# A change to a kernel

A Trainium2 kernel in raw Bass. Each change is traced through the code before it is run; then its result is given, and at the end why.

## The inputs

From the reference program:

~~~python
D_MODEL = 1024
BATCH = 1
SEQ = 256
DEPTH = 2
D_FF = 2816
RET_HEADS = 4
RET_QK_DIM = 128
RET_V_DIM = 128
RET_CHUNK = 128
MLA_HEADS = 8
MLA_NOPE = 64
MLA_ROPE = 32
MLA_V = 64
Q_LORA = 256
KV_LORA = 128
Q_BLOCK = 128
ROPE_THETA = 10000.0
EPS = 1e-6
RET_Q_W = RET_HEADS * RET_QK_DIM
RET_V_W = RET_HEADS * RET_V_DIM
IN_SPLITS = [RET_Q_W, RET_Q_W, RET_V_W, RET_V_W, Q_LORA, KV_LORA, MLA_ROPE]
IN_WIDTH = sum(IN_SPLITS)
IN_OFFSETS = list(np.cumsum(IN_SPLITS)[:-1])
MIX_WIDTH = RET_HEADS * RET_V_DIM + MLA_HEADS * MLA_V
DEPTH_2 = 1
GRID_W = 64
ATTN_HEADS = 8
ATTN_KV_HEADS = 2
GQA_GROUP = ATTN_HEADS // ATTN_KV_HEADS
HEAD_DIM = 64
ROPE_AXIS_DIM = HEAD_DIM // 2
HGRN_HEADS = 4
HGRN_DK = 128
HGRN_DV = 128
HGRN_CHUNK = 32
HGRN_SCALE = HGRN_DK ** -0.5
N_GROUPS = 4
EXPERTS_PER_GROUP = 8
N_EXPERTS = N_GROUPS * EXPERTS_PER_GROUP
TOP_K = 2
D_EXPERT = 512
ATTN_Q_W = ATTN_HEADS * HEAD_DIM
ATTN_KV_W = ATTN_KV_HEADS * HEAD_DIM
HGRN_K_W = HGRN_HEADS * HGRN_DK
def setup_inputs(seed=0):
    out = dict(first_inputs(seed))
    for name, value in second_inputs(seed + 1).items():
        if name != "x":
            out[name + "_2"] = value
    return out
def setup_inputs(seed=0):
    import zlib
    import numpy as np
    out = dict(_drawn_inputs(seed))
    spreads = {}
    factors = {'ret_head_norm': 3.318,
     'q_lat_norm': 7.483,
     'kv_lat_norm': 6.282,
     'qn_nope': 5.081,
     'qn_rope': 8.0,
     'kn_nope': 8.0,
     'kn_rope': 8.0,
     'g_mix_2': 3.902,
     'q_norm_2': 8.0,
     'k_norm_2': 8.0,
     'hgrn_norm_2': 18.97,
     'lb_fwd_2': 3.49,
     'lb_bwd_2': 3.903,
     'b_router_group_2': 30.456,
     'b_router_expert_2': 64.0,
     'g_ffn_2': 8.0,
     'w_router_group_2': 3.465,
     'w_router_expert_2': 3.402,
     'w_exp_gate_2': 3.228,
     'w_exp_up_2': 3.019,
     'w_exp_down_2': 3.013}
    for name, (base, spread) in spreads.items():
        noise = np.random.default_rng([zlib.crc32(name.encode()), seed]).standard_normal(out[name].shape)
        drawn = base * np.exp(spread * noise) if base else spread * noise
        out[name] = __import__('jax').numpy.asarray(drawn.astype(out[name].dtype))
    for name, factor in factors.items():
        out[name] = (out[name] * factor).astype(out[name].dtype)
    return out
~~~

## The kernel

This version passes the check below. Parts that the changes do not touch are left out, as marked.

~~~python
import math
from contextlib import ExitStack
import numpy as np
import concourse.bass as bass
from concourse import mybir
ACT = mybir.ActivationFunctionType
ALU = mybir.AluOpType
F32 = mybir.dt.float32
F32R = mybir.dt.float32r
I32 = mybir.dt.int32
AX = mybir.AxisListType.X
P = 128
D = 1024
S = 256
T = S // P
KC = D // P
# ... lines 17 to 25 left out
RH, RD = 4, 128
MH, NOPE, ROPE = 8, 64, 32
QD = NOPE + ROPE
LAT = 384
NF = RD // 2 + ROPE // 2
MLA_SCALE = QD ** -0.5
AH, AKV, AD = 8, 2, 64
GH, GD, GC = 4, 128, 32
# ... lines 34 to 44 left out
def constants():
    lg = np.log(1.0 - 2.0 ** (-5.0 - np.arange(RH, dtype=np.float64)))
    m, c = np.arange(P)[:, None, None], np.arange(S)[None, None, :]
    rel = (c - m).astype(np.float64)
    decay = np.where(rel >= 0, np.exp(np.maximum(rel, 0) * lg[None, :, None]), 0.0) * RD ** -0.5
    keep = np.where(np.arange(P)[:, None] >= np.arange(P)[None, :], 0.0, -1e30)
    mask = np.concatenate([keep, np.zeros((P, P)), keep], axis=1)
    inv = [1.0 / (np.float32(10000.0) ** (np.arange(0, d, 2, dtype=np.float32) / np.float32(d))) for d in (RD, ROPE)]
    freq = np.broadcast_to(np.concatenate(inv).astype(np.float32), (P, NF))
    ids = [np.repeat(np.arange(S // 64), 64), np.tile(np.arange(64), S // 64)]
    fr = np.float32(10000.0) ** (-np.arange(0, AD // 2, 2, dtype=np.float32) / np.float32(AD // 2))
    angle = np.concatenate([i.astype(np.float32)[:, None] * fr for i in ids], axis=1)
    axial = np.stack([np.cos(angle), np.sin(angle)]).reshape(2, T, P, AD // 2).transpose(2, 0, 1, 3)
# ... lines 58 to 66 left out
    before = np.triu(np.ones((P, P)), 1)
# ... lines 68 to 73 left out
def program(nc, a, out, stages):
    with ExitStack() as ctx:
        def sb(name, shape, dt=F32):
            return ctx.enter_context(nc.sbuf_tensor(name, shape, dt))
        def sem(name):
            return ctx.enter_context(nc.semaphore(name))
        base = (nc.sbuf_base + 31) // 32 * 32
        KB = 1024
        def at(name, shape, kb, dt=F32):
            return nc.alloc_sbuf_tensor_at(name, shape, dt, offset=base + int(kb * KB))
        raw = at("raw", [P, 2, 3, 2 * HALF], 0)
        whi = at("whi", [P, SLOTS, HALF], 48, F32R)
        wlo = at("wlo", [P, SLOTS, HALF], 72, F32R)
        x = at("x", [P, T, D], 96)
        xn = at("xn", [P, T, D], 104)
        hhi = at("hhi", [P, KC, S], 112, F32R)
        hlo = at("hlo", [P, KC, S], 120, F32R)
        gain = at("gain", [P, D], 128)
        gr = at("gr", [P, 2, S], 128)
        rb = at("rb", [P, T, P], 130)
# ... lines 94 to 99 stand in the diff
        act_hi = at("act_hi", [P, 2, S], 138, F32R)
        act_lo = at("act_lo", [P, 2, S], 140, F32R)
        y = at("y", [P, T, D], 142)
        qkT = at("qkT", [P, 2, RH, S], 150)
        rows = at("rows", [P, 2, T, RH * RD], 158)
        v = at("v", [P, T, RH * RD], 166)
        gg = at("gg", [P, T, RH * RD], 170)
        scT = at("scT", [P, RH, 3 * P], 174)
        lat_hi = at("lat_hi", [P, 3, S], 180, F32R)
        lat_lo = at("lat_lo", [P, 3, S], 183, F32R)
        q = at("q", [P, T, MH * QD], 186)
        kvs = at("kvs", [P, T, MH * P], 132)
        b4 = at("b4", [P, T, CB], 104)
        latn = at("latn", [P, T, LAT], 107.5)
        krn = at("krn", [P, T, ROPE], 110.5)
        krt = at("krt", [P, T, ROPE], 110.75)
        tmp = at("tmp", [P, T, RH * RD], 142)
        sq = at("sq", [P, T, 2 * LAT], 158)
        sqq = at("sqq", [P, T, MH * QD], 104)
        sqk = at("sqk", [P, T, MH * NOPE], 120)
        kf = at("kf", [P, T, MH * QD], 174)
        qrt = at("qrt", [P, T, MH * ROPE], 124)
# ... lines 122 to 136 left out
        g_v = at("g_v", [P, T, GH * GD], 172)
        g_ksr = [at(f"g_ksr{d}", [P, T, GH * GD], 176 + 4 * d) for d in range(2)]
        g_aT = [at(f"g_aT{d}", [P, T, GH * P], 184 + 4 * d) for d in range(2)]
        NST = 3
        state = at("state", [P, NST, GH * GD], 104)
        reach = at("reach", [P, 2, P], 110, I32)
        g_64 = at("g_64", [P, 2, AD], 128)
        aqkv = at("aqkv", [P, T, 768], 192.5)
        axial = at("axial", [P, 2, T, AD // 2], 198.5)
        g_hn = at("g_hn", [P, GD], 199)
        g_g = at("g_g", [P, T, GH * GD], 199.5)
# ... lines 148 to 153 left out
        aT_q = at("aT_q", [P, AH, S], 148)
        aT_k = at("aT_k", [P, AKV, S], 156)
# ... lines 156 to 158 left out
        yy = at("yy", [P, T, D], 104)
        gate = [at(f"gate{c}", [P, T, 512], 132 + 4 * c) for c in range(4)]
        merged = at("merged", [P, T, D], 176)
        h_sq = at("h_sq", [P, T, 512], 184)
        ident = at("ident", [P, P], 192)
        decay = at("decay", [P, RH, S], 192.5)
        causal = at("causal", [P, 3 * P], 196.5)
        cos_r = at("cos_r", [P, T, RD // 2], 198)
        sin_r = at("sin_r", [P, T, RD // 2], 198.5)
        cos_m = at("cos_m", [P, T, ROPE // 2], 199)
        sin_m = at("sin_m", [P, T, ROPE // 2], 199.125)
        g_ret = at("g_ret", [P, RH * RD], 199.25)
# ... lines 171 to 173 left out
        small = at("small", [P, 6, 64], 203.5)
        expert_gu = [at(f"expert_gu{e}", [P, KC, Q, 2 * P], kb) for e, kb in enumerate((0, 48, 142))]
        expert_dn = [at(f"expert_dn{e}", [P, FK, D], kb + 32) for e, kb in enumerate((0, 48, 142))]
# ... lines 177 to 186 left out
        cum = at("cum", [P, NE + 1], 124.25, I32)
        one = at("one", [P, T, 12], 124.5)
        diag = at("diag", [P, 8, P], 126)
        y_sb = at("y_sb", [P, D // Q], 136)
# ... lines 191 to 205 left out
        pos_i = at("pos_i", [P, T], 205, I32)
        ang = at("ang", [P, T, NF], 142)
        turns = at("turns", [P, T, NF], 143)
        freq = at("freq", [P, NF], 144)
        sums = at("sums", [P, 2, MH, T], 205.25)
        bank = [ctx.enter_context(nc.psum_tensor(f"bank{i}", [P, 512], F32)) for i in range(8)]
        Y = bank[0:4]
        GU = bank[4:6]
        TR = [bank[6], bank[7], bank[4], bank[5]]
        raw_landed = [[sem(f"raw_landed{p}{j}") for j in range(3)] for p in range(2)]
        hi_ready = sem("hi_ready")
        lo_ready = sem("lo_ready")
        split_used = sem("split_used")
        x_loaded = sem("x_loaded")
        consts_loaded = sem("consts_loaded")
# ... lines 221 to 226 stand in the diff
        gr_ready = sem("gr_ready")
        hq_ready = sem("hq_ready")
        x_ready = sem("x_ready")
        squares_ready = sem("squares_ready")
        xn_ready = sem("xn_ready")
        tr_ready = sem("tr_ready")
        hhi_ready = sem("hhi_ready")
        hlo_ready = sem("hlo_ready")
        th_ready = sem("th_ready")
        sg_ready = sem("sg_ready")
        actf_ready = sem("actf_ready")
        acthi_ready = sem("acthi_ready")
        actlo_ready = sem("actlo_ready")
# ... lines 240 to 272 left out
        aqk_ready = sem("aqk_ready")
# ... lines 274 to 355 left out
        plan = []
        b0, m0 = 0, SLOTS - 1
        moe = stages[-1][0] == "moe"
        for st in stages[:-1] if moe else stages:
            nb = {"ffn": BATCH_FFN, "mid": BATCH_MID, "mix2": BATCH_MIX2}[st[0]]
            plan.append((st, b0, m0))
            b0, m0 = b0 + nb, m0 + 6 * nb
        def batches(i):
            return {"ffn": BATCH_FFN, "mid": BATCH_MID, "mix2": BATCH_MIX2}[plan[i][0][0]]
        def halves(d):
            return [(0, GC // 2), (GC // 2, GC)][::-1 if d else 1]
        def layer(st):
            return 0 if st[0] in ("mix2", "moe") else st[1]
        def kind_index(i):
            return sum(plan[k][0][0] == plan[i][0][0] for k in range(i))
        def turned(i, j=0):
            done = sum({"ffn": KC, "mid": KC + 4, "mix2": KC + 8}[plan[k][0][0]] for k in range(i))
# ... lines 373 to 419 left out
        def last_use(i, k):
            st, b, m = plan[i]
            if st[0] != "ffn":
# ... lines 423 to 426 left out
        def landed_view(par, st, job, half):
            r = raw[:, par, job % 3, :]
            if st[0] == "ffn":
# ... lines 430 to 434 left out
        MID_HALF = [n for _, n in mid_jobs(0)]
        MIX2_HALF = [n for _, n in mix2_jobs()] if "w_in_2" in a else None
# ... lines 437 to 445 left out
        def _(sp):
# ... lines 447 to 454 left out
            def ffn_batch(i, par, cols, wait):
                _, l, n = plan[i][0]
                wg, wu, wd = (a[f"ffn{n}_w_{w}"] for w in ("gate", "up", "down"))
                for j in range(3):
# ... lines 459 to 463 left out
                    else:
                        src = wd[l, bass.ds(cols * 2 * P, 2 * P), :].rearrange("(h p) n -> p h n", p=P)
                        dst = raw[:, par, j, :].rearrange("p (h n) -> p h n", n=D)
# ... lines 467 to 477 left out
            for i, (st, b, m) in enumerate(plan):
                before = [None if i == 0 else last_use(i - 1, batches(i - 1) - 2 + k) for k in range(2)]
                if st[0] == "ffn":
# ... lines 481 to 502 left out
            if moe:
# ... lines 504 to 509 left out
                sp.wait_ge(tr_ready, turned(last, 2) + 4)
                expert(2, 2, None)
                sp.wait_ge(x_ready, 4 * last + 4)
                expert(1, 1, None)
                sp.wait_ge(cum_ready, 1)
                with sp.Fori(0, NE // RING - 1) as r:
                    for j in range(RING):
                        expert(r * RING + (RING + j), j, sp.value_load(cum[0:1, bass.ds(r * RING + (j + 1), 1)],
                                                                       min_val=1, max_val=MAXB))
                for e in range(NE // RING * RING, NE):
                    expert(e, e % RING, sp.value_load(cum[0:1, e - RING + 1:e - RING + 2], min_val=1, max_val=MAXB))
            sp.wait_ge(x_ready, 4 * len(stages))
            sp.dma_start(out[0].rearrange("(t p) d -> p t d", p=P), x[:]).then_inc(stored, 16)
            sp.wait_ge(stored, 16)
# ... lines 524 to 535 stand in the diff
                    for d in range(2):
                        nc.gpsimd.memset(g_aT[d][:], 0.0).then_inc(zero_ready, 1)
# ... lines 538 to 543 stand in the diff
                    last_mid = i
                    l = st[1]
                    for dst, src in [
                        (g_ret[:], a["ret_head_norm"][l:l + 1].rearrange("a h d -> a (h d)")),
                        (g_lat[:, 0:S], a["q_lat_norm"][l:l + 1, :]), (g_lat[:, S:LAT], a["kv_lat_norm"][l:l + 1, :]),
                        (g_q[:, 0:NOPE], a["qn_nope"][l:l + 1, :]), (g_q[:, NOPE:QD], a["qn_rope"][l:l + 1, :]),
# ... lines 550 to 559 stand in the diff
                    (b_router[:, 0:NG], a["b_router_group_2"][0:1, :].broadcast_to([P, NG])),
                    (b_router[:, NG:], a["b_router_expert_2"][0:1, :].broadcast_to([P, NE])),
# ... lines 562 to 567 stand in the diff
                act.wait_ge(raw_landed[par][job % 3], value)
                if not (isinstance(m, int) and m < SLOTS):
                    act.wait_ge(split_used, OPEN + m - (SLOTS - 1))
                src = landed_view(par, st, job, half)
                nc.scalar.activation(slot_view(whi, slot, src), src, ACT.Copy).then_inc(hi_ready, inc)
            def norm_columns(i):
                if i == 0:
                    act.wait_ge(gcols_loaded, 16)
                for k in range(KC):
                    act.wait_ge(tr_ready, turned(i) + k // 2 * 2 + 2)
                    nc.scalar.activation(hhi[:, k, :], bank[4 + k // 2][:, (k % 2) * S:(k % 2 + 1) * S], ACT.Identity,
                                         scale=gcols[:, i, k:k + 1]).then_inc(hhi_ready, 1)
            def norm_square(i, t):
                act.wait_ge(x_ready, 4 * i + 2 * t - 2) if i else act.wait_ge(x_loaded, 32)
                nc.scalar.activation(xn[:, t, :], x[:, t, :], ACT.Square,
                                     accum_out=small[:, 0, t:t + 1]).then_inc(squares_ready, 1)
# ... lines 584 to 597 left out
            def ffn(i):
# ... lines 599 to 632 left out
            def mixer(i):
# ... lines 634 to 639 left out
                for t in range(T):
                    nc.scalar.activation(b4[:, t, :], bank[t][:, 0:CB], ACT.Identity, scale=nr[:, 0, t:t + 1]).then_inc(b4_ready, 1)
                for t in range(T):
                    nc.scalar.activation(sq[:, t, 0:CB], bank[t][:, 0:CB], ACT.Square, scale=nr[:, 0, t:t + 1]).then_inc(b4sq_ready, 1)
# ... lines 644 to 651 left out
                for t in range(T):
                    nc.scalar.activation(v[:, t, :], bank[2 + t][:], ACT.Identity, scale=nr[:, 0, t:t + 1]).then_inc(v_ready, 1)
                splits(17)
                act.wait_ge(split_used, OPEN + mid_pos(i, 9, 1) + 1)
                for t in range(T):
                    nc.scalar.activation(gg[:, t, :], bank[t][:], ACT.Tanh, scale=nr[:, 2, t:t + 1]).then_inc(gth_ready, 1)
# ... lines 658 to 681 left out
                for t in range(T):
                    nc.scalar.activation(sqk[:, t, :].rearrange("p (h c) -> p h c", c=NOPE),
                                         kvs[:, t, :].rearrange("p (h c) -> p h c", c=P)[:, :, 0:NOPE],
# ... lines 685 to 693 left out
                for h in range(MH):
                    for t in range(T):
                        w = slice(0, P) if t == 0 else slice(P, 3 * P)
                        nc.scalar.activation(prob[:, h, w], prob[:, h, w], ACT.Exp, scale=MLA_SCALE,
                                             bias=small[:, 2, 2 * h + t:2 * h + t + 1],
# ... lines 699 to 701 left out
            def mixer2(i):
# ... lines 703 to 706 left out
                def decays(d):
                    act.wait_ge(gr_ready, 22 * kinds("ffn") + 4 * d + 4)
# ... lines 709 to 722 left out
                def gates(c):
                    product(15 + 2 * c)
                    for t in range(T):
                        nc.scalar.activation(gate[c][:, t, :], bank[6 + t][:], ACT.Tanh, scale=nr[:, 2, t:t + 1]).then_inc(gate_th_ready, 1)
# ... lines 727 to 748 left out
                for t in range(T):
                    nc.scalar.activation(g_v[:, t, :], bank[4 + t][:], ACT.Identity, scale=nr[:, 0, t:t + 1]).then_inc(v2_ready, 1)
                splits(21)
                product(9)
                for t in range(T):
                    nc.scalar.activation(aqkv[:, t, 0:512], bank[6 + t][:], ACT.Identity, scale=nr[:, 0, t:t + 1]).then_inc(aq2_ready, 1)
# ... lines 755 to 758 left out
                for t in range(T):
                    nc.scalar.activation(aqkv[:, t, 512:768], bank[4 + t][:, 0:S], ACT.Identity, scale=nr[:, 0, t:t + 1]).then_inc(aq2_ready, 1)
# ... lines 761 to 763 left out
                for t in range(T):
                    nc.scalar.activation(g_g[:, t, :], bank[6 + t][:], ACT.Tanh, scale=nr[:, 2, t:t + 1]).then_inc(hgth_ready, 1)
# ... lines 766 to 780 left out
                for g in range(6):
# ... lines 782 to 784 left out
                    dst = aT_q[0:AD, 4 * e:4 * e + 4, t * P:(t + 1) * P] if e < 2 else aT_k[0:AD, :, t * P:(t + 1) * P]
                    nc.scalar.activation(dst, bank[2 + g % 4][0:AD, 0:n * P].rearrange("p (h c) -> p h c", c=P),
# ... lines 787 to 789 left out
                for G in range(AKV):
# ... lines 791 to 793 left out
                    for h in range(4):
                        for t in range(T):
                            c = 8 * G + 2 * h + t
                            nc.scalar.activation(a_pr[:, h, t, :], bank[2 + h][:, t * S:(t + 1) * S], ACT.Exp, scale=AD ** -0.5,
                                                 bias=small[:, 2, c:c + 1],
# ... lines 799 to 803 left out
            def experts(i):
# ... lines 805 to 820 left out
                with act.Fori(0, total) as k:
# ... lines 822 to 824 left out
                    nc.scalar.activation(y_sb[:], bank[5][:, 0:D // Q], ACT.Copy).then_inc(y_copied, 1)
            def sines():
# ... lines 827 to 829 left out
                for (s_, n0, n1) in ((sin_r, 0, RD // 2), (sin_m, RD // 2, NF)):
# ... lines 831 to 833 left out
            for i, (st, b, m) in enumerate(plan):
                if i:
                    norm_square(i, 0)
                norm_columns(i)
                if i == 0:
                    first_splits(0)
                    norm_square(i, 0)
                norm_square(i, 1)
                if i == 0:
                    sines()
                {"ffn": ffn, "mid": mixer, "mix2": mixer2}[st[0]](i)
            if moe:
                for t in range(T):
                    norm_square(len(plan), t)
                experts(len(plan))
# ... lines 849 to 854 stand in the diff
                    step.then_inc(dve_step, 1)
                dve.wait_ge(dve_step, steps[0])
            def split_lo(st, par, job, half, m, slot, inc=1):
                dve.wait_ge(hi_ready, m + 1)
                src = landed_view(par, st, job, half)
                nc.vector.tensor_tensor(slot_view(wlo, slot, src), src,
                                        slot_view(whi, slot, src).bitcast(F32), ALU.subtract).then_inc(lo_ready, inc)
            def first_splits(i):
# ... lines 863 to 876 stand in the diff
                if i == 0:
                    dve.wait_ge(gcols_loaded, 16)
                for k in range(KC):
                    dve.wait_ge(hhi_ready, turned(i) + k // 2 * 2 + 2)
                    nc.vector.scalar_tensor_tensor(hlo[:, k, :], bank[4 + k // 2][:, (k % 2) * S:(k % 2 + 1) * S],
                                                   gcols[:, i, k:k + 1], hhi[:, k, :].bitcast(F32),
# ... lines 883 to 890 stand in the diff
                    for t in range(T):
                        nc.vector.tensor_copy(rb[:, t, :], nr[:, 0, t:t + 1].broadcast_to([P, P])).then_inc(rb_ready, 1)
            def columns(n):
                for g in range(4):
                    t, h = g // 2, g % 2
                    dve.wait_ge(hhi_ready, n + g + 1)
                    nc.vector.tensor_tensor(hlo[:, 4 * h:4 * h + 4, t * P:(t + 1) * P],
                                            TR[g][:].rearrange("p (k c) -> p k c", c=P),
                                            hhi[:, 4 * h:4 * h + 4, t * P:(t + 1) * P].bitcast(F32),
                                            ALU.subtract).then_inc(hlo_ready, 1)
            def update_x(i, scale):
                for t in range(T):
                    dve.wait_ge(y_ready, T * i + t + 1)
                    for h in range(2):
                        by = nr[:, scale, t:t + 1] if isinstance(scale, int) else scale
# ... lines 906 to 908 left out
            def ffn(i):
# ... lines 910 to 951 left out
            def sum_squares(c0, src, n):
                return nc.vector.tensor_reduce(small[:, 0, c0:c0 + n], src, AX, ALU.add)
            def mixer(i):
# ... lines 955 to 957 left out
                def rope(t, o, src, ready):
                    c = cos_r[:, t:t + 1, :].broadcast_to([P, 2 * RH, RD // 2])
                    s_ = sin_r[:, t:t + 1, :].broadcast_to([P, 2 * RH, RD // 2])
                    xx = src.rearrange("p (g d) -> p g d", d=RD // 2)
                    r = rows[:, o, t, :]
                    by = nr[:, 0, t:t + 1]
                    link(nc.vector.scalar_tensor_tensor(r.rearrange("p (g d) -> p g d", d=RD // 2), xx, by, c, ALU.mult, ALU.mult),
                         nc.vector.scalar_tensor_tensor(tmp[:, t, :].rearrange("p (g d) -> p g d", d=RD // 2), xx, by, s_,
                                                        ALU.mult, ALU.mult))
                    r = r.rearrange("p (h s d) -> p h s d", s=2, d=RD // 2)
                    w = tmp[:, t, :].rearrange("p (h s d) -> p h s d", s=2, d=RD // 2)
                    nc.vector.tensor_tensor(r[:, :, 0, :], r[:, :, 0, :], w[:, :, 1, :], ALU.subtract)
                    nc.vector.tensor_tensor(r[:, :, 1, :], r[:, :, 1, :], w[:, :, 0, :], ALU.add).then_inc(ready, 1)
                splits(5)
# ... lines 972 to 980 stand in the diff
                    for o, (c0, c1) in enumerate([(0, S), (S, LAT)]):
                        nc.vector.scalar_tensor_tensor(latn[:, t, c0:c1], b4[:, t, c0:c1],
                                                       r[:, 2 * o + t:2 * o + t + 1], g_lat[:, c0:c1],
                                                       ALU.mult, ALU.mult).then_inc(latn_ready, 1)
                link(*[nc.vector.scalar_tensor_tensor(krn[:, t, :], b4[:, t, LAT:CB], r[:, 4 + t:5 + t],
                                                      g_k[:, NOPE:QD], ALU.mult, ALU.mult) for t in range(T)])
                hr = ROPE // 2
                link(*[nc.vector.tensor_tensor(krt[:, :, k * hr:(k + 1) * hr], krn[:, :, k * hr:(k + 1) * hr], sin_m[:], ALU.mult)
                       for k in range(2)])
                link(*[nc.vector.tensor_tensor(krn[:, :, k * hr:(k + 1) * hr], krn[:, :, k * hr:(k + 1) * hr], cos_m[:], ALU.mult)
                       for k in range(2)])
                link(nc.vector.tensor_tensor(krn[:, :, 0:hr], krn[:, :, 0:hr], krt[:, :, hr:ROPE], ALU.subtract),
                     nc.vector.tensor_tensor(krn[:, :, hr:ROPE], krn[:, :, hr:ROPE], krt[:, :, 0:hr], ALU.add))
# ... lines 994 to 1012 left out
                for t in range(T):
                    nc.vector.scalar_tensor_tensor(gg[:, t, :], gg[:, t, :], nr[:, 2, t:t + 1], g_ret[:],
                                                   ALU.mult, ALU.mult).then_inc(gg_ready, 1)
                splits(21)
                for h in range(RH):
                    dve.wait_ge(rsc_ready, RH * z + h + 1)
                    nc.vector.tensor_tensor(scT[:, h, 0:S], bank[4 + h][:, 0:S], decay[:, h, :], ALU.mult)
                    nc.vector.tensor_tensor(scT[:, h, S:3 * P], bank[4 + h][:, S:3 * P], decay[:, h, 0:P],
                                            ALU.mult).then_inc(scT_ready, 1)
                splits(23)
                qv = q[:].rearrange("p t (h d) -> p (t h) d", d=QD)
                kv_ = kf[:].rearrange("p t (h d) -> p (t h) d", d=QD)
                kn = kvs[:].rearrange("p t (h d) -> p (t h) d", d=P)[:, :, 0:NOPE]
                sqv = sqq[:].rearrange("p t (h d) -> p (t h) d", d=QD)
                def spread(c0, n):
                    return r[:, c0:c0 + 16].rearrange("p (g o) -> p g o", o=1).broadcast_to([P, 16, n])
                def over_heads(g, n):
# ... lines 1030 to 1037 stand in the diff
                for t in range(T):
                    qr_ = q[:, t, :].rearrange("p (h d) -> p h d", d=QD)[:, :, NOPE:QD]
                    w = qrt[:, t, :].rearrange("p (h d) -> p h d", d=ROPE)
                    c = cos_m[:, t:t + 1, :].broadcast_to([P, MH, hr])
                    s_ = sin_m[:, t:t + 1, :].broadcast_to([P, MH, hr])
                    link(*[nc.vector.tensor_tensor(w[:, :, k * hr:(k + 1) * hr], qr_[:, :, k * hr:(k + 1) * hr], s_, ALU.mult)
                           for k in range(2)])
                    link(*[nc.vector.tensor_tensor(qr_[:, :, k * hr:(k + 1) * hr], qr_[:, :, k * hr:(k + 1) * hr], c, ALU.mult)
                           for k in range(2)])
                    nc.vector.tensor_tensor(qr_[:, :, 0:hr], qr_[:, :, 0:hr], w[:, :, hr:ROPE], ALU.subtract)
                    nc.vector.tensor_tensor(qr_[:, :, hr:ROPE], qr_[:, :, hr:ROPE], w[:, :, 0:hr], ALU.add).then_inc(qf_ready, 1)
# ... lines 1049 to 1056 stand in the diff
                        c = slice(h * RD, (h + 1) * RD)
                        nc.vector.scalar_tensor_tensor(y[:, t, c], bank[4 + t][:, c], r[:, RH * t + h:RH * t + h + 1],
                                                       gg[:, t, c], ALU.mult, ALU.mult).then_inc(yret_ready, 1)
# ... lines 1060 to 1067 stand in the diff
                    nc.vector.tensor_copy(kf[:, t, :].rearrange("p (h d) -> p h d", d=QD)[:, :, NOPE:QD],
                                          krn[:, t:t + 1, :].broadcast_to([P, MH, ROPE])).then_inc(kf_ready, 1)
                splits(29)
                for h in range(MH):
                    dve.wait_ge(msc_ready, MH * z + h + 1)
                    nc.vector.tensor_tensor(prob[:, h, :], bank[h][:, 0:3 * P], causal[:], ALU.add).then_inc(masked_ready, 1)
                dve.wait_ge(masked_ready, MH * (z + 1))
                mx = small[:, 5, 0:16].rearrange("p (h t) -> p h t", t=T)
                link(nc.vector.tensor_reduce(mx[:, :, 0], prob[:, :, 0:P], AX, ALU.max),
                     nc.vector.tensor_reduce(mx[:, :, 1], prob[:, :, P:3 * P], AX, ALU.max))
                nc.vector.tensor_scalar(small[:, 2, 0:16], small[:, 5, 0:16], -MLA_SCALE, None, ALU.mult).then_inc(negmax_ready, 1)
                for g in range(6):
                    dve.wait_ge(ptr_ready, 6 * z + g + 1)
# ... lines 1081 to 1084 left out
                for t in range(T):
                    nc.vector.tensor_tensor(y[:, t, 512:D].rearrange("p (h d) -> p h d", d=NOPE),
                                            bank[6 + t][:].rearrange("p (h d) -> p h d", d=NOPE),
                                            sums[:, 1, :, t:t + 1].broadcast_to([P, MH, NOPE]), ALU.mult).then_inc(ymla_ready, 1)
# ... lines 1089 to 1091 left out
            def mixer2(i):
                st, b, m = plan[i]
                splits = splitter(i)
                r = small[:, 3, :]
# ... lines 1096 to 1141 left out
                def states(d):
                    dve.wait_ge(dec2_ready, d + 1)
                    for s_ in range(NCH - 1):
# ... lines 1145 to 1152 left out
                        for h in range(GH):
                            c = slice(h * GD, (h + 1) * GD)
# ... lines 1155 to 1182 left out
                for h in range(GH):
                    nc.vector.scalar_tensor_tensor(g_q2[:, h, :], g_hq[:, h, :], GD ** -0.5, g_q2[:, h, :],
# ... lines 1185 to 1196 left out
                for t in range(T):
                    nc.vector.scalar_tensor_tensor(g_g[:, t, :].rearrange("p (h d) -> p h d", d=GD),
                                                   g_g[:, t, :].rearrange("p (h d) -> p h d", d=GD), nr[:, 2, t:t + 1],
                                                   g_hn[:].rearrange("p (o d) -> p o d", o=1).broadcast_to([P, GH, GD]),
                                                   ALU.mult, ALU.mult).then_inc(gg2_ready, 1)
                dve.wait_ge(zero_ready, 2)
                mask_scores(0)
                weigh(1)
                splits(33)
                states(0)
                mask_scores(1)
                splits(37)
                states(1)
                nh = AH + AKV
# ... lines 1211 to 1218 stand in the diff
                link(*[nc.vector.tensor_tensor(heads(aqkv, t), heads(aqkv, t), r[:, nh * t:nh * (t + 1)].rearrange(
                    "p (h o) -> p h o", o=1).broadcast_to([P, nh, AD]), ALU.mult) for t in range(T)])
                link(*[nc.vector.tensor_tensor(heads(aqkv, t)[:, h0:h1, :], heads(aqkv, t)[:, h0:h1, :],
                                               g_64[:, e:e + 1, :].broadcast_to([P, h1 - h0, AD]), ALU.mult)
                       for t in range(T) for e, (h0, h1) in enumerate([(0, AH), (AH, nh)])])
                def pair(w, t, e):
                    return heads(w, t).rearrange("p h (d s) -> p h d s", s=2)[:, :, :, e]
                for o, dst in ((1, a_w), (0, aqkv)):
                    link(*[nc.vector.tensor_tensor(pair(dst, t, e), pair(aqkv, t, e),
                                                   axial[:, o, t:t + 1, :].broadcast_to([P, nh, AD // 2]), ALU.mult)
                           for t in range(T) for e in range(2)])
                for t in range(T):
                    nc.vector.tensor_tensor(pair(aqkv, t, 0), pair(aqkv, t, 0), pair(a_w, t, 1), ALU.subtract)
                    nc.vector.tensor_tensor(pair(aqkv, t, 1), pair(aqkv, t, 1), pair(a_w, t, 0), ALU.add).then_inc(aqk_ready, 1)
                splits(41)
# ... lines 1234 to 1241 stand in the diff
                        c = slice(h * GD, (h + 1) * GD)
                        nc.vector.scalar_tensor_tensor(yy[:, t, 512 + h * GD:512 + (h + 1) * GD], bank[t][:, c],
                                                       r[:, GH * t + h:GH * t + h + 1], g_g[:, t, c],
                                                       ALU.mult, ALU.mult).then_inc(yh_ready, 1)
                dve.wait_ge(yh_ready, 8)
                splits(45)
                for G in range(AKV):
                    c = slice(8 * G, 8 * G + 8)
                    tops = []
                    for h in range(4):
                        dve.wait_ge(as_ready, 4 * G + h + 1)
                        link(nc.vector.tensor_reduce(small[:, 5, 8 * G + 2 * h:8 * G + 2 * h + 2],
                                                     bank[2 + h][:].rearrange("p (t c) -> p t c", c=S), AX, ALU.max))
                    nc.vector.tensor_scalar(small[:, 2, c], small[:, 5, c], -(AD ** -0.5), None, ALU.mult).then_inc(amax_ready, 1)
# ... lines 1256 to 1264 left out
                for t in range(T):
                    nc.vector.tensor_tensor(yy[:, t, 0:512].rearrange("p (h d) -> p h d", d=AD),
                                            bank[t][:].rearrange("p (h d) -> p h d", d=AD),
                                            sums[:, 1, :, t:t + 1].broadcast_to([P, AH, AD]), ALU.mult).then_inc(ya_ready, 1)
# ... lines 1269 to 1272 left out
                    link(*[nc.vector.scalar_tensor_tensor(merged[:, t, c * 512:(c + 1) * 512], gate[c][:, t, :], 1.0,
                                                          bank[2 * c + t][:], ALU.add, ALU.mult) for t in range(T)])
                splits(53)
                for c in range(2):
                    product(24 + c)
                    link(*[nc.vector.scalar_tensor_tensor(h_sq[:, t, :], gate[2 + c][:, t, :], 1.0,
                                                          bank[4 + 2 * c + t][:], ALU.add, ALU.mult) for t in range(T)])
                    for t in range(T):
                        w = merged[:, t, c * 512:(c + 1) * 512]
                        nc.vector.tensor_tensor(w, w, h_sq[:, t, :], ALU.add).then_inc(merged_ready, 1)
                    dve.wait_ge(merged_ready, 2 * c + 2)
                columns(turned(i, 2))
                splits(59)
# ... lines 1286 to 1294 stand in the diff
                                                   ALU.mult, ALU.mult).then_inc(xn_ready, 1)
            def experts(i):
                low = route[:, 0:NE]
                c = NE
                first_slot = route[:, c:c + MAXB + 1]
                c += MAXB + 1
                slot_of = route[:, c:c + MAXB + 1]
                c += MAXB + 1
                limits = route[:, c:c + S // BS - 1]
                c += S // BS - 1
                iota = route[:, c:c + NE]
                V = nc.vector
                def value(j, t=slice(0, T)):
# ... lines 1308 to 1368 left out
                link(*[V.scalar_tensor_tensor(e8[:, t, :], blocks[:, 0, :], float(BS), bank[5][:, t * NE:(t + 1) * NE],
# ... lines 1370 to 1384 left out
                def slots_to_columns(value_):
                    dve.wait_ge(gathered, value_)
                    V.transpose(h_e[:].rearrange("p k s -> p (k s)"), bank[6][:, 0:D // Q]).then_inc(he_ready, 1)
# ... lines 1388 to 1407 left out
            def angles():
                dve.wait_ge(consts_loaded, 64)
                pf = small[:, 0, 0:T]
# ... lines 1411 to 1420 left out
                link(nc.vector.tensor_scalar(cos_r[:], turns[:, :, 0:RD // 2], -2.0, 1.0, ALU.mult, ALU.add),
                     nc.vector.tensor_scalar(cos_m[:], turns[:, :, RD // 2:NF], -2.0, 1.0, ALU.mult, ALU.add))
            for i, (st, b, m) in enumerate(plan):
# ... lines 1424 to 1429 left out
                {"ffn": ffn, "mid": mixer, "mix2": mixer2}[st[0]](i)
            if moe:
# ... lines 1432 to 1436 left out
        def _(pe):
# ... lines 1438 to 1466 left out
            def ffn(i):
# ... lines 1468 to 1507 left out
            def mixer(i):
# ... lines 1509 to 1562 left out
                for g in range(4):
                    o, t = g // 2, g % 2
                    for h in range(RH):
# ... lines 1566 to 1579 left out
                for h in range(RH):
# ... lines 1581 to 1593 left out
                pe.wait_ge(scT_ready, RH * (z + 1))
                for t in range(T):
                    for h in range(RH):
                        o = bank[4 + t][:, h * RD:(h + 1) * RD]
                        vh = slice(h * RD, (h + 1) * RD)
# ... lines 1599 to 1628 left out
                for t in range(T):
                    for h in range(MH):
                        o = bank[6 + t][:, h * NOPE:(h + 1) * NOPE]
                        c = slice(h * P + NOPE, (h + 1) * P)
# ... lines 1633 to 1639 left out
            def mixer2(i):
# ... lines 1641 to 1661 left out
                def linear_columns(jobs, banks):
                    for e, (job, half) in enumerate(halves_of(jobs)):
                        wh, wl = split_parts(job, half, 512)
                        for kk in range(2):
# ... lines 1666 to 1668 left out
                            for h in range(GH):
                                c = slice(h * GD, (h + 1) * GD)
# ... lines 1671 to 1700 left out
                def across(d):
                    for s_ in range(NCH):
# ... lines 1703 to 1706 left out
                        if s_ < NCH - 1:
                            if k >= 2:
                                pe.wait_ge(state_ready, k - 1)
                            for h in range(GH):
                                c = slice(h * GD, (h + 1) * GD)
                                ins = nc.tensor.matmul(bank[4 + k % 2][:, c], g_ksr[d][pj, t, c], g_v[pj, t, c], start=True, stop=True)
                            ins.then_inc(kvp_ready, 1)
                        if s_:
                            pe.wait_ge(state_ready, k)
                            for h in range(GH):
                                c = slice(h * GD, (h + 1) * GD)
# ... lines 1718 to 1747 left out
                for g in range(6):
                    t, e = divmod(g, 3)
                    pe.wait_ge(aqk_ready, 2)
                    if g >= 4:
                        pe.wait_ge(aT_ready, g - 3)
                    for h in range(4 if e < 2 else 2):
                        ins = nc.tensor.transpose(bank[2 + g % 4][0:AD, h * P:(h + 1) * P],
                                                  aqkv[:, t, (4 * e + h) * AD:(4 * e + h + 1) * AD], ident[:])
                    ins.then_inc(atr_ready, 1)
                gates(3)
                for G in range(AKV):
# ... lines 1759 to 1761 left out
                    for h in range(4):
                        for t in range(T):
                            ins = nc.tensor.matmul(bank[2 + h][:, t * S:(t + 1) * S], aT_q[0:AD, 4 * G + h, t * P:(t + 1) * P],
                                                   aT_k[0:AD, G, :], start=True, stop=True)
# ... lines 1766 to 1774 left out
                    for t in range(T):
                        for h in range(4):
                            for k in range(2):
                                ins = nc.tensor.matmul(bank[t][:, (4 * G + h) * AD:(4 * G + h + 1) * AD], a_pT[:, 4 * h + 2 * t + k, :],
                                                       aqkv[:, k, 640 + G * AD:640 + (G + 1) * AD], start=k == 0, stop=k == 1)
# ... lines 1780 to 1803 left out
            def experts(i):
# ... lines 1805 to 1841 left out
                def gather():
                    for t in range(T):
                        for q_ in range(Q):
                            ins = nc.tensor.matmul(bank[6][BS * q_:BS * (q_ + 1), 0:D // Q], take[:, t, :],
                                                   xn[:, t, q_ * (D // Q):(q_ + 1) * (D // Q)], start=t == 0, stop=t == 1,
# ... lines 1847 to 1851 left out
                def block_of(k, j, landed):
# ... lines 1853 to 1868 left out
                    for c in range(FK):
                        for q_ in range(Q):
                            ins = nc.tensor.matmul(bank[5][BS * q_:BS * (q_ + 1), 0:D // Q], e_hidT[:, c, :],
                                                   expert_dn[j][:, c, q_ * (D // Q):(q_ + 1) * (D // Q)],
# ... lines 1873 to 1893 left out
            for i, (st, b, m) in enumerate(plan):
                norm_columns(i)
                {"ffn": ffn, "mid": mixer, "mix2": mixer2}[st[0]](i)
            if moe:
                experts(len(plan))
STAGES = [st for l in range(DEPTH) for st in (("ffn", l, 1), ("mid", l), ("ffn", l, 2))] + [("mix2",), ("moe",)]
def kernel(**inputs):
# ... lines 1901 to 1906 left out
    arrays["lb_cols"] = np.ascontiguousarray(bounds.reshape(2, 2, GH, GD).transpose(3, 0, 1, 2))
# ... lines 1908 to 1910 left out
    arrays["exp_dn"] = np.ascontiguousarray(down.reshape(NE, Q, FK, BS, D).transpose(0, 1, 3, 2, 4).reshape(NE, P, FK * D))
# ... lines 1912 to 1918 left out
    out = nc.dram_tensor("out", (1, S, D), F32, kind="ExternalOutput").ap()
# ... lines 1920 to 1922 left out
~~~

## The check

Each version is built for the chip and then run in the instruction-level simulator with its race detector on. The run must end, and the outputs must be finite and agree with the reference within bounds. A version can fail by a data race, a semaphore race, a deadlock, NaN or inf, wrong values, a read of memory that it has not written, or a refusal by the build. The simulator fills memory that was never written with NaN and refuses most reads of bytes that still belong to an earlier tile.

## Change 1, to the kernel above

~~~diff
--- before.py
+++ after.py
@@ -94,6 +94,7 @@
         rcol = at("rcol", [P, S], 206)
         gcols = at("gcols", [P, len(NORMS), KC], 207)
         nr = at("nr", [P, 3, T], 207.25)
+        minus_half = at("minus_half", [P, 32], 207.375)
         th = at("th", [P, 2, S], 132)
         sg = at("sg", [P, 2, S], 134)
         act_f = at("act_f", [P, 2, S], 136)
@@ -221,6 +222,9 @@
         gain_loaded = sem("gain_loaded")
         gcols_loaded = sem("gcols_loaded")
         nr_ready = sem("nr_ready")
+        half_ready = sem("half_ready")
+        mean_ready = sem("mean_ready")
+        root_ready = sem("root_ready")
         rb_ready = sem("rb_ready")
         rcol_made = sem("rcol_made")
         rcol_ready = sem("rcol_ready")
@@ -524,12 +528,20 @@
         @block.gpsimd
         def _(gp):
             last_mid = None
+            means = [0]
+            def rsqrt(w, y=small[:, 3, :]):
+                means[0] += 1
+                gp.wait_ge(mean_ready, means[0])
+                nc.gpsimd.tensor_tensor(y[:, 0:w], small[:, 1, 0:w], minus_half[:, 0:w], ALU.pow).then_inc(root_ready, 1)
+            nc.gpsimd.memset(minus_half[:], -0.5).then_inc(half_ready, 1)
+            gp.wait_ge(half_ready, 1)
             for i, (st, b, m) in enumerate(plan):
                 if st[0] == "mix2":
                     gp.wait_ge(x_ready, 4 * i)
                     for dst, src in [(axial[:], a["axial"]), (lb_in[:], a["lb_cols"]),
                                      (g_hn[:], a["hgrn_norm_2"][0:1, :].broadcast_to([P, GD]))]:
                         gp.dma_start(dst, src).then_inc(m2_loaded, 16)
+                    rsqrt(T, nr[:, 0, :])
                     gp.wait_ge(rcol_ready, rcol_index(i) + 1)
                     for dst, src in [(carry[:], a["carry"]), (reach[:], a["reach"])]:
                         gp.dma_start(dst, src).then_inc(late_loaded, 16)
@@ -538,6 +550,13 @@
                     gp.wait_ge(t2_ready, 4)
                     for e, src in enumerate((a["q_norm_2"], a["k_norm_2"])):
                         gp.dma_start(g_64[:, e, :], src[0:1, :].broadcast_to([P, AD])).then_inc(late_loaded, 16)
+                    rsqrt(T * (AH + AKV))
+                    if moe:
+                        gp.wait_ge(aqk_ready, 2)
+                        gp.dma_start(gain[:], a["g_ffn_2"][0:1, :].broadcast_to([P, D])).then_inc(gain_loaded, 16)
+                    rsqrt(T * GH)
+                if st[0] == "ffn":
+                    rsqrt(T, nr[:, 0, :])
                 if st[0] == "mid":
                     if last_mid is not None:
                         gp.wait_ge(x_ready, 4 * last_mid + 4)
@@ -550,10 +569,12 @@
                         (g_k[:, 0:NOPE], a["kn_nope"][l:l + 1, :]), (g_k[:, NOPE:QD], a["kn_rope"][l:l + 1, :]),
                     ]:
                         gp.dma_start(dst, src.broadcast_to([P, dst.shape[1]])).then_inc(mgain_loaded, 16)
+                    rsqrt(T, nr[:, 0, :])
+                    rsqrt(6)
+                    rsqrt(32)
+                    rsqrt(T * RH)
+                    rsqrt(16)
             if moe:
-                i = len(plan)
-                gp.wait_ge(aqk_ready, 2)
-                gp.dma_start(gain[:], a["g_ffn_2"][0:1, :].broadcast_to([P, D])).then_inc(gain_loaded, 16)
                 gp.wait_ge(ya_ready, 2)
                 for dst, src in [
                     (w_router[:], a["router"]),
@@ -562,6 +583,7 @@
                     (route[:], a["route"]), (square[:], a["square"]),
                 ]:
                     gp.dma_start(dst, src).then_inc(route_loaded, 16)
+                rsqrt(T)
         @block.scalar
         def _(act):
             def split_hi(st, par, value, job, half, m, slot, inc=1):
@@ -849,6 +871,7 @@
         @block.vector
         def _(dve):
             steps = [0]
+            roots = [0]
             def link(*ins):
                 for step in ins:
                     steps[0] += 1
@@ -863,14 +886,10 @@
                 st, b, m = plan[i]
                 for o, (job, half) in enumerate([(0, 0), (1, 0), (0, 1), (1, 1)]):
                     split_lo(st, b % 2, job, half, first4(m)[o], first4(m)[o], 2 if o == 1 else 1)
-            def rsqrt(w, y):
-                h, o = small[:, 1, 0:w], small[:, 4, 0:w]
-                link(nc.vector.tensor_scalar(o.bitcast(I32), h.bitcast(I32), 1, None, ALU.logical_shift_right))
-                link(nc.vector.tensor_scalar(y.bitcast(I32), o.bitcast(I32), -1.0, float(0x5f3759df), ALU.mult, ALU.add))
-                for _ in range(3):
-                    link(nc.vector.tensor_tensor(o, y, y, ALU.mult))
-                    link(nc.vector.scalar_tensor_tensor(o, o, -0.5, h, ALU.mult, ALU.mult))
-                    link(nc.vector.scalar_tensor_tensor(y, o, 1.5, y, ALU.add, ALU.mult))
+            def rsqrt(means):
+                means[-1].then_inc(mean_ready, 1)
+                roots[0] += 1
+                dve.wait_ge(root_ready, roots[0])
             def mean_eps(c0, c1, n):
                 return nc.vector.tensor_scalar(small[:, 1, c0:c1], small[:, 0, c0:c1], 1.0 / n, EPS, ALU.mult, ALU.add)
             def norm_columns(i):
@@ -883,8 +902,7 @@
                                                    ALU.mult, ALU.subtract).then_inc(hlo_ready, 1)
             def norm_scale(i):
                 dve.wait_ge(squares_ready, 2 * i + 2)
-                link(mean_eps(0, T, D))
-                rsqrt(T, nr[:, 0, :])
+                rsqrt([mean_eps(0, T, D)])
                 nc.vector.tensor_scalar(nr[:, 1, :], nr[:, 0, :], 0.25, None, ALU.mult)
                 nc.vector.tensor_scalar(nr[:, 2, :], nr[:, 0, :], 0.5, None, ALU.mult).then_inc(nr_ready, 1)
                 if plan[i][0][0] != "mid":
@@ -972,9 +990,8 @@
                 dve.wait_ge(b4sq_ready, 2 * z + 2)
                 link(sum_squares(0, sq[:, :, 0:S], 2),
                      sum_squares(2, sq[:, :, S:LAT], 2), sum_squares(4, sq[:, :, LAT:CB], 2))
-                link(mean_eps(0, 2, S), mean_eps(2, 4, P), mean_eps(4, 6, ROPE))
+                rsqrt([mean_eps(0, 2, S), mean_eps(2, 4, P), mean_eps(4, 6, ROPE)])
                 r = small[:, 3, :]
-                rsqrt(6, r[:, 0:6])
                 dve.wait_ge(mgain_loaded, 112 * (z + 1))
                 dve.wait_ge(b4_ready, 2 * z + 2)
                 for t in range(T):
@@ -1030,8 +1047,7 @@
                     return g.rearrange("p (o d) -> p o d", o=1).broadcast_to([P, 16, n])
                 dve.wait_ge(qsq_ready, 2 * z + 2)
                 link(sum_squares(0, sqv[:, :, 0:NOPE], 16), sum_squares(16, sqv[:, :, NOPE:QD], 16))
-                link(mean_eps(0, 16, NOPE), mean_eps(16, 32, ROPE))
-                rsqrt(32, r[:, 0:32])
+                rsqrt([mean_eps(0, 16, NOPE), mean_eps(16, 32, ROPE)])
                 link(nc.vector.tensor_tensor(qv[:, :, 0:NOPE], qv[:, :, 0:NOPE], spread(0, NOPE), ALU.mult),
                      nc.vector.tensor_tensor(qv[:, :, NOPE:QD], qv[:, :, NOPE:QD], spread(16, ROPE), ALU.mult))
                 link(nc.vector.tensor_tensor(qv, qv, over_heads(g_q[:], QD), ALU.mult))
@@ -1049,8 +1065,7 @@
                 for t in range(T):
                     dve.wait_ge(yrsq_ready, 2 * z + t + 1)
                     link(sum_squares(RH * t, sq[:, t, 0:512].rearrange("p (h d) -> p h d", d=RD), RH))
-                link(mean_eps(0, T * RH, RD))
-                rsqrt(T * RH, r[:, 0:T * RH])
+                rsqrt([mean_eps(0, T * RH, RD)])
                 dve.wait_ge(gg_ready, 2 * z + 2)
                 for t in range(T):
                     for h in range(RH):
@@ -1060,8 +1075,7 @@
                 dve.wait_ge(yret_ready, 8 * z + 8)
                 dve.wait_ge(ksq_ready, 2 * z + 2)
                 link(sum_squares(0, sqk[:].rearrange("p t (h d) -> p (t h) d", d=NOPE), 16))
-                link(mean_eps(0, 16, NOPE))
-                rsqrt(16, r[:, 0:16])
+                rsqrt([mean_eps(0, 16, NOPE)])
                 link(nc.vector.tensor_tensor(kv_[:, :, 0:NOPE], kn, spread(0, NOPE), ALU.mult))
                 link(nc.vector.tensor_tensor(kv_[:, :, 0:NOPE], kv_[:, :, 0:NOPE], over_heads(g_k[:, 0:NOPE], NOPE), ALU.mult))
                 for t in range(T):
@@ -1211,8 +1225,7 @@
                 dve.wait_ge(asq_ready, 2)
                 dve.wait_ge(late_loaded, 64)
                 link(sum_squares(0, a_sq[:].rearrange("p t (h d) -> p (t h) d", d=AD), T * nh))
-                link(mean_eps(0, T * nh, AD))
-                rsqrt(T * nh, r[:, 0:T * nh])
+                rsqrt([mean_eps(0, T * nh, AD)])
                 def heads(w, t):
                     return w[:, t, 0:640].rearrange("p (h d) -> p h d", d=AD)
                 dve.wait_ge(aq2_ready, 4)
@@ -1234,8 +1247,7 @@
                 for t in range(T):
                     dve.wait_ge(osq_ready, t + 1)
                     link(sum_squares(GH * t, h_sq[:, t, :].rearrange("p (h d) -> p h d", d=GD), GH))
-                link(mean_eps(0, T * GH, GD))
-                rsqrt(T * GH, r[:, 0:T * GH])
+                rsqrt([mean_eps(0, T * GH, GD)])
                 dve.wait_ge(gg2_ready, 2)
                 for t in range(T):
                     for h in range(GH):
@@ -1286,9 +1298,8 @@
                 update_x(i, 0.5)
             def norm_rows(i):
                 dve.wait_ge(squares_ready, 2 * i + 2)
-                link(mean_eps(0, T, D))
+                rsqrt([mean_eps(0, T, D)])
                 r = small[:, 3, 0:T]
-                rsqrt(T, r)
                 dve.wait_ge(gain_loaded, 16)
                 for t in range(T):
                     nc.vector.scalar_tensor_tensor(xn[:, t, :], x[:, t, :], r[:, t:t + 1], gain[:],
~~~

### Trace

1. The diff, hunk by hunk.
- New SBUF tensor `minus_half` [P, 32] fp32 at 207.375 KiB.
- New semaphores `half_ready`, `mean_ready`, `root_ready`.
- GpSimd: `rsqrt(w, y)` waits `mean_ready`, runs `tensor_tensor` with `ALU.pow` from `small[:, 1]` and `minus_half` into `y`, increments `root_ready`; one `memset` of `minus_half`.
- GpSimd mix2: `rsqrt(T, nr[:, 0, :])`, `rsqrt(20)`, the `gain` DMA moved in, `rsqrt(8)`; ffn: one call.
- GpSimd mid: five calls, widths 2, 6, 32, 8, 16.
- GpSimd moe: `gain` DMA and `i = len(plan)` removed; `rsqrt(T)` after the `route_loaded` DMAs.
- VectorE: Newton `rsqrt` replaced by an increment of `mean_ready` and a wait on `root_ready`; eight call sites drop `link(mean_eps...)`.

2. Space. `nr` starts at 207.25 KiB = 212224 and holds 3·2·4 = 24 bytes, to 212248. `minus_half` starts at 207.375·1024 = 212352 and holds 128 bytes, to 212480. No overlap with `nr`, `gcols` (207 KiB upward, below `nr`) or `rcol` (206 to 207 KiB). The Trainium skill, "SBUF — State Buffer", gives 224 KiB less 16 KiB of scratch, 212992 bytes, which leaves 512 bytes for the rounding of `base`. The tensors of lines 191 to 205 are left out. On the printed numbers it fits.

3. First read of `minus_half`. `memset(minus_half[:], -0.5).then_inc(half_ready, 1)` is followed by `gp.wait_ge(half_ready, 1)` before any `pow`. All 32 columns are written; the widest read is 32.

4. Operand legality. All three operands are fp32 SBUF starting at partition 0; none is PSUM. Widths match: `nr[:, 0, :][:, 0:2]`, `small[:, 1, 0:2]`, `minus_half[:, 0:2]`. Whether GpSimd `tensor_tensor` accepts `ALU.pow` the Trainium skill does not say; this stays an open chance of refusal. The base is mean + `EPS` > 0, so x^-0.5 is finite and is the value the Newton loop approximated.

5. Call order on both engines. `plan` = ffn, mid, ffn, ffn, mid, ffn, mix2, then moe.
GpSimd `means`: ffn 1; mid 2–6 (2, 6, 32, 8, 16); ffn 7; ffn 8; mid 9–13; ffn 14; mix2 15–17 (2, 20, 8); moe 18 (2).
VectorE: `norm_scale` once a stage, then in `mixer` the calls for widths 6, 32, `T * RH` = 8, 16; in `mixer2` `T * nh` = 20 and `T * GH` = 8; `norm_rows` last. The widths and targets agree: `nr[:, 0, :]` for `norm_scale`, `small[:, 3, :]` otherwise. The call sites of `norm_scale` and `norm_rows` (lines 1424–1436) are left out. Total 18 on each side.

6. Handshake. Increment n+1 of `mean_ready` is issued after `dve.wait_ge(root_ready, n)`, and increment n+1 of `root_ready` after `gp.wait_ge(mean_ready, n+1)`. Each wait can be met by one increment only, so no semaphore race arises here.

7. Do the unmarked `mean_eps` writes reach the `pow` ordered? At roots 3, `mean_eps(0, 2, S)` and `mean_eps(2, 4, P)` carry no increment; only `means[-1]` does. At roots 4, `mean_eps(0, 16, NOPE)` is likewise unmarked. The reader is on another engine and waits for the third instruction's completion. The Trainium skill, "PSUM — Partial Sum Buffer", states that the VectorE queue is strict FIFO and that an increment attached to an engine instruction fires on its completion; it warns against a trailing nop, and the increment here sits on a real `tensor_scalar`. The earlier writes entered the same FIFO ahead of it, so `gp.wait_ge(mean_ready, 3)` is taken to cover columns 0:6. The page states completion order outright only for matmuls, so this is the least firmly closed access.

8. Write over `small[:, 3]` against earlier VectorE readers. `pow` n follows `mean_eps` n, which follows a `link` on `sum_squares`.
- Means 4 (32): readers of `r` into `latn` and `krn` are followed by several `link` waits on later instructions.
- Means 5 (8): the `spread` readers are inside `link(...)`.
- Means 6 (16): `dve.wait_ge(yret_ready, 8 * z + 8)` covers all eight readers.
- Means 17: the `r[:, nh * t:...]` readers are linked. Means 18: `dve.wait_ge(yh_ready, 8)`.
Each overwrite has a wait ahead of it.

9. Write over `nr[:, 0, :]`. The write moves from VectorE to GpSimd but is still behind `dve.wait_ge(squares_ready, 2 * i + 2)` through `mean_ready`. `squares_ready` comes from ScalarE's `norm_square(i, t)`, issued after that engine's readers of `nr` in stage i−1 and after `x_ready`. The reads `tensor_scalar(nr[:, 1, :], nr[:, 0, :], ...)` and the `rb` copies come after `dve.wait_ge(root_ready, ...)`; ScalarE's use follows `nr_ready`. The next `mean_eps` rewrites `small[:, 1]` only after `root_ready`, which marks the end of the `pow` that read it.

10. Waits lost with the Newton block: its `link`s on `dve_step`. `steps[0]` counts increments as they are traced, so the values shrink together. `small[:, 4]` loses a writer; no printed line reads it. The read of `small[:, 0]` by `mean_eps` is complete before the next `sum_squares`, since `root_ready` follows `mean_ready`.

11. Deadlock, mid. GpSimd issues the seven `mgain_loaded` DMAs (112) before `rsqrt(T, ...)`, so `dve.wait_ge(mgain_loaded, 112 * (z + 1))` needs no later call. For i = 4, `gp.wait_ge(x_ready, 4 * 1 + 4)` = 8 was met before means 7. The DMAs for i = 1 now issue after means 1 instead of at once: later, not blocked.

12. Deadlock, mix2 (i = 6). `gp.wait_ge(x_ready, 24)` is the end of stage 5, which needs means ≤ 14. Means 15 precedes `gp.wait_ge(rcol_ready, ...)`; `rcol` depends on `rb`, copied from `nr[:, 0]`, so that order is the needed one. Means 16 follows the four `late_loaded` DMAs (64) and both memsets; VectorE reaches roots 16 after `zero_ready` 2 and `late_loaded` 64, all issued earlier on GpSimd. The increments of `t2_ready` are left out; GpSimd already had to pass that wait before `late_loaded` could reach 64. `gp.wait_ge(aqk_ready, 2)` sits between means 16 and 17; VectorE increments `aqk_ready` twice between roots 16 and 17. No cycle.

13. The moved `gain` DMA. `gain` (128–132 KiB) overlays `g_64`, `gr`, `rb`. Its guard is still `aqk_ready` ≥ 2, which follows the linked `g_64` reads, and it still follows the `g_64` DMAs through `late_loaded` 64. `gain_loaded` reaches 16 from this one printed DMA. The removed `i` is not used in the printed moe lines.

14. Moe. `gp.wait_ge(ya_ready, 2)` is met in `mixer2` after roots 17; means 18 comes from `norm_rows`, later on VectorE, and the DMAs between them block on nothing.

15. Weighing. No printed line gives a certain fault: counts pair up 18 to 18, no cycle forms, the space fits. Remaining risks, in the order met: refusal of `ALU.pow` on GpSimd at build, then a race report on the riskiest new access, the `pow` read of `small[:, 1, 0:6]` whose first two writers are unmarked, closed by `means[-1].then_inc(mean_ready, 1)` with `gp.wait_ge(mean_ready, means[0])`. The forecast is a pass.

Verdict before the run: it passes the check (chance of passing: 66 in 100).

### Result

The version passed the check. It also gave the right result on a Trainium2 chip.

## Why change 1 passed

A near version was refused by the build:

~~~text
AssertionError: tensor_scalar on nc.gpsimd: op0=pow and op1=bypass must each be one of bypass, add, subtract, mult, max, min, is_equal, is_gt, is_ge, is_le, is_lt, the Pool engine's TENSOR_SCALAR op set (neuron-cc: NCC_IXCG966 "Instruction engine check failed (Pool)"; a bit-vector op pair is a Vector-engine-only form there, NCC_IBIR766). not_equal and the bit-vector ops run on nc.vector.tensor_scalar; divide, pow, mod and abs_max on neither engine's tensor_scalar
  line 1927, in kernel: program(nc, aps, out, STAGES)
  line 526, in program: @block.gpsimd
  line 555, in _: rsqrt(T, nr[:, 0, :])
[cut]
~~~

From that version to this one:

~~~diff
--- before.py
+++ after.py
@@ -95,4 +95,5 @@
         gcols = at("gcols", [P, len(NORMS), KC], 207)
         nr = at("nr", [P, 3, T], 207.25)
+        minus_half = at("minus_half", [P, 32], 207.375)
         th = at("th", [P, 2, S], 132)
         sg = at("sg", [P, 2, S], 134)
@@ -222,4 +223,5 @@
         gcols_loaded = sem("gcols_loaded")
         nr_ready = sem("nr_ready")
+        half_ready = sem("half_ready")
         mean_ready = sem("mean_ready")
         root_ready = sem("root_ready")
@@ -531,5 +533,7 @@
                 means[0] += 1
                 gp.wait_ge(mean_ready, means[0])
-                nc.gpsimd.tensor_scalar(y[:, 0:w], small[:, 1, 0:w], -0.5, None, ALU.pow).then_inc(root_ready, 1)
+                nc.gpsimd.tensor_tensor(y[:, 0:w], small[:, 1, 0:w], minus_half[:, 0:w], ALU.pow).then_inc(root_ready, 1)
+            nc.gpsimd.memset(minus_half[:], -0.5).then_inc(half_ready, 1)
+            gp.wait_ge(half_ready, 1)
             for i, (st, b, m) in enumerate(plan):
                 if st[0] == "mix2":
~~~

The place most likely to break was the new instruction itself: `ALU.pow` on GpSimd. The near version wrote it as `nc.gpsimd.tensor_scalar(y[:, 0:w], small[:, 1, 0:w], -0.5, None, ALU.pow)`, and the build refused it at the first call, `rsqrt(T, nr[:, 0, :])`. The rule comes from the message: the Pool engine's TENSOR_SCALAR op set holds no `pow`, and "divide, pow, mod and abs_max" run on neither engine's `tensor_scalar`.

This version uses `nc.gpsimd.tensor_tensor(..., minus_half[:, 0:w], ALU.pow)`, so the exponent is a tensor and that op-set check is not met. That `tensor_tensor` accepts `pow` is shown by the build and the correct run on the chip.

The tensor exponent needs its own write: `memset(minus_half[:], -0.5).then_inc(half_ready, 1)` and `gp.wait_ge(half_ready, 1)` fill 32 columns before any read, and the widest call is `rsqrt(32)`.

The rest holds by the handshake: `mean_ready` and `root_ready` alternate through 18 calls, GpSimd's widths follow VectorE's order, and the `gain` DMA with `gp.wait_ge(aqk_ready, 2)` sits between `rsqrt(T * (AH + AKV))` and `rsqrt(T * GH)`, where VectorE has incremented `aqk_ready` twice.

The trace in hindsight. A clause of step 8 is false: it says each `mean_eps` follows a `link` on `sum_squares`, but call 18, in `norm_rows`, follows `dve.wait_ge(squares_ready, 2 * i + 2)` on ScalarE's sums; the wait that the step names for that call, `dve.wait_ge(yh_ready, 8)`, still holds. Steps 5, 6 and 12 carried the pass; the 18 calls, the widths and the 512 bytes left for the rounding of `base` recount. Step 4 named the real risk, `ALU.pow` on GpSimd, and left it open without separating `tensor_tensor` from `tensor_scalar`; the build and the chip run settle it for `tensor_tensor`. Step 7's doubt over the unmarked `mean_eps` writes is settled for the race detector; the Trainium skill, "PSUM — Partial Sum Buffer", gives VectorE strict FIFO, and one correct chip run proves no completion order. Steps 2, 5, 9, 10, 12 and 14 rested on left-out lines: the other tensors, the call sites of `norm_scale` and `norm_rows`, readers of `nr` and `small[:, 4]`, `t2_ready`, `rcol_ready`.

To carry over. When an ALU op moves to GpSimd, check it against the op set of the exact instruction form: `pow` is refused in `tensor_scalar` but built and ran in `tensor_tensor`. The tensor exponent then needs a full write before its first read; this version also puts a semaphore wait between the two, and no run shows the kernel without that wait.
